# A change to a kernel

A Trainium2 kernel in raw Bass. Each change is traced through the code before it is run; then its result is given, and at the end why.

## The inputs

From the reference program:

~~~python
D_MODEL = 1024
BATCH = 1
SEQ = 512
DEPTH = 2
N_MIXERS = 4
F32 = jnp.float32
ROPE_THETA = 10000.0
DEEPNORM_ALPHA = (2.0 * DEPTH) ** 0.25
DEEPNORM_BETA = (8.0 * DEPTH) ** -0.25
LN_EPS = 1e-5
NEG_INF = -1e30
D_FF = ((8 * D_MODEL + 3 * 256 - 1) // (3 * 256)) * 256
RWKV_HEAD_DIM = 64
RWKV_HEADS = D_MODEL // RWKV_HEAD_DIM
RWKV_LORA_DECAY = 64
RWKV_LORA_ICLR = 64
RWKV_LORA_GATE = 128
RWKV_GN_EPS = 64e-5
GDN_HEAD_DIM = 128
GDN_HEADS = D_MODEL // GDN_HEAD_DIM
GDN_CONV = 4
GDN_CHUNK = 64
GDN_QKV = 3 * GDN_HEADS * GDN_HEAD_DIM
GDN_PROJ = 4 * GDN_HEADS * GDN_HEAD_DIM + 2 * GDN_HEADS
DIFF_HEADS = 8
DIFF_HEAD_DIM = D_MODEL // (2 * DIFF_HEADS)
ATTN_Q_BLOCK = 128
SWA_HEAD_DIM = 64
SWA_Q_HEADS = D_MODEL // SWA_HEAD_DIM
SWA_KV_HEADS = SWA_Q_HEADS // 8
SWA_WINDOW = 128
SWA_QKV = (SWA_Q_HEADS + 2 * SWA_KV_HEADS) * SWA_HEAD_DIM
N_MIXERS_2 = 2
SSD_D_INNER = 2 * D_MODEL
SSD_HEAD_DIM = 64
SSD_N_HEADS = SSD_D_INNER // SSD_HEAD_DIM
SSD_N_GROUPS = 4
def setup_inputs(seed=0):
    out = dict(first_inputs(seed))
    for name, value in second_inputs(seed + 1).items():
        if name != "x":
            out[name + "_2"] = value
    return out
def setup_inputs(seed=0):
    import zlib
    import numpy as np
    out = dict(_drawn_inputs(seed))
    spreads = {}
    factors = {'rwkv_w1': 5.496,
     'rwkv_w2': 5.271,
     'rwkv_a0': 3.896,
     'rwkv_gn_g': 6.497,
     'rwkv_gn_b': 7.539,
     'gdn_norm_g': 6.526,
     'ssd_conv_b_2': 3.652,
     'ssd_d_2': 8.0,
     'ssd_norm_w_2': 4.989,
     'moe_b_router_group_2': 8.0,
     'moe_b_router_expert_2': 8.0}
    for name, (base, spread) in spreads.items():
        noise = np.random.default_rng([zlib.crc32(name.encode()), seed]).standard_normal(out[name].shape)
        drawn = base * np.exp(spread * noise) if base else spread * noise
        out[name] = jnp.asarray(drawn.astype(out[name].dtype))
    for name, factor in factors.items():
        out[name] = (out[name] * factor).astype(out[name].dtype)
    return out
~~~

## The kernel

This version passes the check below. Parts that the changes do not touch are left out, as marked.

~~~python
import concourse.bass as bass
import numpy as np
from concourse import mybir
from concourse.alu_op_type import AluOpType as ALU
from contextlib import ExitStack
F32 = mybir.dt.float32
I32 = mybir.dt.int32
U32 = mybir.dt.uint32
ACT = mybir.ActivationFunctionType
AX = mybir.AxisListType
P = 128
T = 512
D = 1024
TT = T // P
DK = D // P
BANK = 512
# ... lines 17 to 32 left out
    def sb(self, name, shape, dt=F32):
        return self.stack.enter_context(self.nc.sbuf_tensor(f"{self.name}_{name}", shape, dt))
    def ps(self, name, shape, dt=F32):
        return self.stack.enter_context(self.nc.psum_tensor(f"{self.name}_{name}", shape, dt))
# ... lines 37 to 67 left out
    def __init__(self, k, st, ring, shape, space=None):
        self.count, self.ahead, self.need = ring, k.ahead, k.ahead.total
# ... lines 70 to 72 left out
        self.first = k.ahead.view([P] + shape)
# ... lines 74 to 104 left out
        last = nc.tensor.matmul(out, lhsT, rhs, start=(i == 0), stop=(i == len(pairs) - 1))
# ... lines 106 to 111 left out
class Ada:
    CW = 512
    CHUNKS = 6 * D // CW
    ROW = (4, 5, 10, 11)
    def __init__(self, nc, k, st, ada_w, ada_b, ga_dram, chunks, sums, per=4):
        self.nc, self.k, self.ga_dram, self.chunks, self.sums = nc, k, ga_dram, chunks, sums
        self.half = self.CW // 2
# ... lines 119 to 126 left out
        self.acc_done, self.summed, self.taken, self.stored = (st.sem("ada_acc_done"), st.sem("ada_summed"), st.sem("ada_taken"),
                                                               st.sem("ada_stored"))
# ... lines 129 to 145 left out
    def part(self, dve, at):
        nc = self.nc
        n, i = at // self.parts, at % self.parts
        if i == 0:
            dve.wait_ge(self.bias_in, 16 * (n + 1))
            if n:
                dve.wait_ge(self.summed, n)
        dve.wait_ge(self.loaded[at % 2], 16 * (at // 2 + 1))
        for q in range(self.per):
            kt = i * self.per + q
            ins = nc.vector.scalar_tensor_tensor(self.acc[:, :], self.ring[:, at % 2, q, :], self.k.cond[:, kt:kt + 1],
                                                 self.acc[:, :] if kt else self.bias[:, :], ALU.mult, ALU.add)
            if kt < DK - 1:
                ins.then_inc(self.step_done, 1)
                self.steps += 1
                dve.wait_ge(self.step_done, self.steps)
            else:
                ins.then_inc(self.acc_done, 1)
                dve.wait_ge(self.acc_done, n + 1)
        dve.sem_inc(self.freed, 1)
# ... lines 166 to 181 left out
    def scalar(self, act, n):
# ... lines 183 to 194 left out
        else:
            part = (c // 6) * 2 + (c % 6) // 2
# ... lines 197 to 202 left out
    ps = st.ps("ada_sums", [P, BANK])
    return [ps[:, i * BANK // 2:(i + 1) * BANK // 2] for i in range(2)]
def start_stage(nc, k, tables, x, low_rank, ada_w, ada_b, turn):
    CW, N, HALF = Ada.CW, 4, 6
    parts = (slice(0, HALF), slice(HALF, DK))
    scale, shift = turn
    with Stage(nc, "const") as st:
# ... lines 210 to 212 left out
        turned, xt, sums = st.ps("turned", [P, len(tables), BANK]), st.ps("xt", [P, 2, BANK]), st.ps("sums", [P, 2, BANK])
# ... lines 214 to 218 left out
        zeroed, bias_in, step_done, acc_done, summed, taken = (st.sem("zeroed"), st.sem("bias_in"), st.sem("acc_step"), st.sem("acc_done"),
# ... lines 220 to 374 left out
class Norm:
# ... lines 376 to 391 left out
        V, g, b = self.nc.vector, self.k.cold[:, 0, self.at, :], self.k.cold[:, 1, self.at, :]
# ... lines 393 to 401 left out
    def vector_tile(self, step, tt, ys, ready=None, ps=None):
# ... lines 403 to 461 left out
        for tt in range(TT):
# ... lines 463 to 472 left out
    def take(self, act, tt, ps):
        if self.turn is None:
            return
        act.wait_ge(self.cols_done, 1)
        act.wait_ge(self.turned, tt + 1)
        for d in range(self.by_act(tt)):
            last = act.activation(self.k.ut[:, d, 1 + tt * P:1 + (tt + 1) * P], ps[:, d // 4, (d % 4) * P:(d % 4 + 1) * P],
                                  ACT.Identity, bias=self.cols[:, 1, d:d + 1], scale=self.cols[:, 0, d:d + 1])
        last.then_inc(self.taken_a, 1)
# ... lines 482 to 492 left out
        for tt in range(TT):
# ... lines 494 to 497 left out
def project_norm_stage(nc, k, name, h, n_k, w, ga_row, ln_g, ln_b, turn, out, at, ahead=True, follow=False, router=None):
    RING, PER = 4, 2
    loads = n_k // PER
    HEAD = max(1 if ahead else 0, loads - RING)
    with Stage(nc, name) as st:
# ... lines 503 to 507 left out
        rows_in, used, made, dstep = st.sem("rows_in"), st.sem("used"), st.sem("made"), st.sem("dve_step")
        logits_made, logits_kept = st.sem("logits_made"), st.sem("logits_kept")
        logits = y[:, 0, 1, 0:2 * Router.N].rearrange("p (t n) -> p t n", t=2)
        wv = w.rearrange("(k p) n -> p k n", p=P)
        with nc.Block() as block:
# ... lines 513 to 524 left out
            def _(pe):
                def products(n, tt, halves=(0, 1)):
                    for q in range(PER):
                        kk = n * PER + q
# ... lines 529 to 593 left out
class Seven:
    BANKS, KH = 7, DK // 2
    P1, P5, P6, P7, P4 = range(5)
    def __init__(self, nc, k, st, name, width, fold=None):
        self.nc, self.k, self.width = nc, k, width
        self.fold = fold if fold is not None else (lambda ap: ap)
        self.ps = st.ps("seven", [P, self.BANKS, BANK])
        self.p1, self.u2, self.u3 = (st.sb(f"seven_{n}", [P, 2, width]) for n in ("p1", "u2", "u3"))
        self.once_done, self.sums_done, self.made = st.sem("once_done"), st.sem("sums_done"), st.sem("seven_made")
# ... lines 603 to 645 left out
    def first(self, act, n):
# ... lines 647 to 654 left out
        V, f, u2, u3 = self.nc.vector, self.fold, self.u2[:, n % 2, :], self.u3[:, n % 2, :]
# ... lines 656 to 706 left out
class SevenTokens(Seven):
    CW = 256
# ... lines 709 to 715 left out
        for half in range(2):
# ... lines 717 to 724 left out
        V, s, x = self.nc.vector, self.s, self.x
# ... lines 726 to 748 left out
def ffn_stages(nc, k, l, w_in, w_out, ga_row, ln_g, ln_b, turn, out, ada_args):
    CW, RING = 256, 3
# ... lines 751 to 755 left out
            both, act_out = st.sb("both", [P, 2, 2, T]), st.sb("act_out", [P, 2, T])
# ... lines 757 to 828 left out
def inverse_stage(nc, k, name, lt, n_items):
    LEVELS = 7
    W = 4 * P
    with Stage(nc, name) as st:
# ... lines 833 to 836 left out
        tt_ = st.sb("tt", [P, 2, W])
        px, pz, pzt = st.ps("px", [P, 2, BANK]), st.ps("pz", [P, 2, BANK]), st.ps("pzt", [P, 2, BANK])
        src_in, masked, x_made, x_taken = st.sem("src_in"), st.sem("masked"), st.sem("x_made"), st.sem("x_taken")
        z_made, zt_made, t_joined, joined = st.sem("z_made"), st.sem("zt_made"), st.sem("t_joined"), st.sem("joined")
        N = n_items // 2
# ... lines 842 to 916 left out
def rwkv_stages(nc, k, p, x, ga_row, ln_g, ln_b, gn_g_row, gn_b_row, turn, out, ada_args):
    with Stage(nc, "rwkv") as outer:
# ... lines 919 to 924 left out
        with Stage(nc, "rwkv_proj") as st:
            CW, RING, BANKS = 256, 2, 5
# ... lines 927 to 939 left out
            ps = st.ps("ps", [P, BANKS, BANK])
            norm, bon = st.ps("norm", [P, 2, BANK]), st.ps("bon", [P, TT, RWKV_HEADS])
            loaded = [st.sem(f"loaded{i}") for i in range(RING)]
            mixed, made, taken, dstep = st.sem("mixed"), st.sem("made"), st.sem("taken"), st.sem("dve_step")
# ... lines 944 to 1117 left out
        with Stage(nc, "rwkv_rec") as st:
            ITEMS, GR, LEVELS, HB = NC * 4, 4, 7, P // 2
            W = 4 * HB
            N, PHASES = ITEMS // 2, 7
# ... lines 1122 to 1136 left out
            px, pzt, ps = st.ps("px", [P, 2, BANK]), st.ps("pzt", [P, 2, BANK]), st.ps("ps", [P, 4, BANK])
# ... lines 1138 to 1165 left out
            with nc.Block() as block:
# ... lines 1167 to 1221 left out
                def _(pe):
# ... lines 1223 to 1320 left out
                    def slot(i, q):
                        if i:
                            scan(*item(i, q))
                        elif q == 9:
                            pe.wait_ge(s["rows_in"], 32)
                            pe.wait_ge(s["mixed"], DK)
                            accumulate(nc, ps[:, C_, :], [(g1[:, kk, :], mix[:, kk, :]) for kk in range(DK)]).then_inc(s["glow_made"], 1)
                        elif q == 13:
                            ada.tensor(pe, 0)
                        else:
                            keep_busy(nc, k, spare, 3)
# ... lines 1332 to 1383 left out
                def _(act):
                    def take_turned(c):
                        act.wait_ge(s["turn_made"], c + 1)
                        for half in range(2):
                            last = act.activation(bh[:, half * 4:half * 4 + 4, chunk(c)],
                                                  ps[:, A + half, :].rearrange("p (d t) -> p d t", d=4), ACT.Copy)
                        last.then_inc(s["turn_taken"], 1)
# ... lines 1391 to 1412 left out
                    def slot(i, q):
                        if i:
                            scan(*item(i, q))
                        elif q == 9:
                            act.wait_ge(s["glow_made"], 1)
                            act.activation(sg[:, :], ps[:, C_, :], ACT.Sigmoid).then_inc(s["sg_done"], 1)
                        elif q == 13:
                            ada.scalar(act, 0)
# ... lines 1421 to 1433 left out
                def _(dve):
# ... lines 1435 to 1523 left out
                    def slot(i, q):
                        if i:
                            scan(*item(i, q))
                        elif q < 8:
                            mixes(q)
                        elif q < 12:
                            ada.part(dve, q - 8)
# ... lines 1531 to 1538 left out
                    for i in range(N + 1):
                        for lv in range(LEVELS):
# ... lines 1541 to 1549 left out
                            for h in range(2 if i < N and lv else 0):
                                if lv < LEVELS - 1:
                                    dve.wait_ge(s["z_made"], 10 * i + 2 * (lv - 1) + h + 1)
                                    nc.vector.tensor_tensor(t[:, h, :], t[:, h, :], px[:, h, 0:W], ALU.add).then_inc(s["t_joined"], 1)
# ... lines 1554 to 1585 left out
def transpose_stage(nc, k, name, jobs):
    with Stage(nc, name) as st:
        ps = st.ps("ps", [P, 4, BANK])
        made, taken_a, taken_d = st.sem("made"), st.sem("taken_by_act"), st.sem("taken_by_dve")
        with nc.Block() as block:
            @block.tensor
            def _(pe):
                for n, (srcs, _) in enumerate(jobs):
# ... lines 1594 to 1597 left out
                    last.then_inc(made, 1)
            @block.scalar
            def _(act):
                for n in range(0, len(jobs), 2):
                    act.wait_ge(made, n + 1)
                    act.activation(jobs[n][1], ps[:, n % 4, :].rearrange("p (a t) -> p a t", a=4), ACT.Copy).then_inc(taken_a, 1)
            @block.vector
            def _(dve):
                for n in range(1, len(jobs), 2):
                    dve.wait_ge(made, n + 1)
                    nc.vector.tensor_copy(jobs[n][1], ps[:, n % 4, :].rearrange("p (a t) -> p a t", a=4)).then_inc(taken_d, 1)
def gdn_stages(nc, k, a, ga_row, ln_g, ln_b, turn, out):
    H, HW = GDN_HEADS, P
    w_in = a["gdn_w_in"][0]
    with Stage(nc, "gdn") as outer:
# ... lines 1613 to 1617 left out
        with Stage(nc, "gdn_proj") as st:
            CW, RING, BANKS = 256, 2, 5
# ... lines 1620 to 1629 left out
            ps, norm = st.ps("ps", [P, BANKS, BANK]), st.ps("norm", [P, 2, BANK])
# ... lines 1631 to 1637 left out
            with nc.Block() as block:
                @block.sync
                def _(sp):
                    sp.dma_start(small[:, :, :], small_w.rearrange("(k p) n -> p k n", p=P)).then_inc(s["small_in"], 16)
                    for n in range(len(w)):
                        if ring.reused(n) is not None:
                            sp.wait_ge(s["made"], 2 * (ring.reused(n) + 1))
# ... lines 1645 to 1658 left out
                def _(pe):
                    for g_ in range(GROUPS):
# ... lines 1661 to 1682 left out
                        last.then_inc(s["made"], 1)
                        if g_ == 1:
                            pe.wait_ge(s["small_in"], 16)
                            accumulate(nc, norm[0:2 * H, 0, :], [(small[:, kk, :], k.ut[:, kk, 1:T + 1]) for kk in range(DK)]).then_inc(s["small_across"], 1)
# ... lines 1687 to 1708 left out
                def _(act):
# ... lines 1710 to 1718 left out
                    def units(n):
                        act.wait_ge(s["norm_done"], n + 1)
                        act.activation(root_of(n), norm[:, n % 2, :], ACT.Copy, bias=1e-6).then_inc(s["norm_taken"], 1)
                        if n % H == H - 1:
                            act.wait_ge(s["norm_taken"], n + 1)
                            for m in range(n - H + 1, n + 1):
                                act.activation(root_of(m), root_of(m), ACT.Sqrt).then_inc(s["root_done"], 1)
                    def turned(h):
                        act.wait_ge(s["turn_made"], h + 1)
                        act.activation(v[:, :, h * P:(h + 1) * P], norm[:, h % 2, :].rearrange("p (t n) -> p t n", t=TT), ACT.Copy).then_inc(s["turn_taken"], 1)
                    for g_ in range(GROUPS + 1):
                        if g_ < GROUPS:
                            act.wait_ge(s["made"], g_ + 1)
                        if g_ < N_FEAT:
                            if g_ >= 2:
                                act.wait_ge(s["conv_done"], g_ - 1)
                            act.activation(raw[:, g_ % 2, CONV - 1:], ps[:, g_ % BANKS, :], ACT.Copy).then_inc(s["raw_done"], 1)
# ... lines 1736 to 1751 left out
                def _(dve):
# ... lines 1753 to 1784 left out
                    first = H + 4
# ... lines 1786 to 1796 left out
        with Stage(nc, "gdn_rec") as st:
            ITEMS, LEVELS, HB, PHASES = NC * 2, 7, P // 2, 7
            N, W = ITEMS // 2, 4 * HB
# ... lines 1800 to 1811 left out
            px, pzt, ps = st.ps("px", [P, 2, BANK]), st.ps("pzt", [P, 2, BANK]), st.ps("ps", [P, 4, 4, P])
# ... lines 1813 to 1824 left out
            with nc.Block() as block:
# ... lines 1826 to 1830 left out
                def _(pool):
# ... lines 1832 to 1834 left out
                    for i in range(N):
                        for lv in range(LEVELS - 1):
                            for h in range(2):
# ... lines 1838 to 1848 left out
                                if lv == 1:
                                    part = at[:, 2 * i + h, :, :]
                                    nc.gpsimd.tensor_tensor(part, part, k.causal[:, 1:2, :].to_broadcast([P, 4, P]), ALU.mult).then_inc(s["at_masked"], 1)
                @block.tensor
                def _(pe):
# ... lines 1854 to 1915 left out
                    def slot(i, q):
                        if i:
                            scan(*item(i, q))
                        elif q % PHASES == 1:
                            pe.wait_ge(s["low_taken"], 2 + q // PHASES)
                            low(2 + q // PHASES)
                        elif q in (0, 2):
                            keep_busy(nc, k, pzt[:, 0, W:W + P], 3)
# ... lines 1924 to 1975 left out
                def _(act):
# ... lines 1977 to 1979 left out
                    def take_turned(c):
                        act.wait_ge(s["turn_made"], c + 1)
                        for half in range(2):
                            last = act.activation(yt[:, half * 4:half * 4 + 4, chunk(c)], ps[:, A + half, :, :], ACT.Copy)
                        last.then_inc(s["turn_taken"], 1)
# ... lines 1985 to 1987 left out
                    def scan(n, phase):
# ... lines 1989 to 2007 left out
                        if phase == 5:
                            act.wait_ge(s["u_made"], n + 1)
                            act.activation(u[:, :, :], ps[:, D_, :, :], ACT.Copy).then_inc(s["u_taken"], 1)
                        if phase == 6 and n >= 2 and n % 2 == 0:
                            root((n - 2) // 2)
                    def slot(i, q):
                        if i:
                            scan(*item(i, q))
                        elif q % PHASES == 1:
                            decay(2 + q // PHASES)
                    for n in range(2):
                        decay(n)
                    for i in range(N + 1):
                        for lv in range(LEVELS):
                            for h in range(2 if lv and i < N else 0):
                                act.wait_ge(s["x_made"], i * 2 * LEVELS + 2 * lv + h + 1)
                                rows_ = slice(0, P) if lv < LEVELS - 1 else blocks[1]
                                act.activation(lx[rows_, h, :], px[rows_, h, 0:W], ACT.Copy).then_inc(s["x_taken"], 1)
# ... lines 2026 to 2031 left out
                def _(dve):
# ... lines 2033 to 2105 left out
                    def slot(i, q):
                        if i:
                            scan(*item(i, q))
                        elif q % PHASES == 1:
                            arguments(2 + q // PHASES)
                        elif q % PHASES == 2:
                            take_low(2 + q // PHASES)
                    for b in blocks:
                        nc.vector.tensor_copy(level[b, :, :], k.level[b, 0:LEVELS - 1, b]).then_inc(s["compact"], 1)
                        nc.vector.tensor_copy(eye[b, :], k.ident[b, b]).then_inc(s["compact"], 1)
# ... lines 2116 to 2120 left out
                    for i in range(N + 1):
                        for lv in range(LEVELS):
                            n = i * 2 * LEVELS + 2 * lv
                            if i < N and lv == 0:
                                for h in range(2):
# ... lines 2126 to 2128 left out
                                    nc.vector.tensor_tensor(q4(t[:, h, :]), identity, q4(px[:, h, 0:W]), ALU.add).then_inc(s["t_joined"], 1)
                                    nc.vector.tensor_tensor(q4(tt_[:, h, :]), identity, q4(ltm[:, h, 0, :]), ALU.add).then_inc(s["joined"], 1)
                            slot(i, 2 * lv)
                            for h in range(2 if i < N and lv else 0):
                                if lv < LEVELS - 1:
                                    dve.wait_ge(s["z_made"], 10 * i + 2 * (lv - 1) + h + 1)
                                    nc.vector.tensor_tensor(t[:, h, :], t[:, h, :], px[:, h, 0:W], ALU.add).then_inc(s["t_joined"], 1)
# ... lines 2136 to 2151 left out
SSD_HEADS, SSD_GROUPS, SSD_INNER = 32, 4, 2048
SSD_EPS = 1e-5
B_NORM_W = CONV * QKV_TILES
def ssd_stages(nc, k, a, ln_g, ln_b, turn, out):
    H, G, E, N, HP = SSD_HEADS, SSD_GROUPS, SSD_HEADS // SSD_GROUPS, P, 64
# ... lines 2157 to 2160 left out
    with Stage(nc, "ssd") as outer:
        z = outer.sb("z", [P, TT, SSD_INNER])
        with Stage(nc, "ssd_mix") as mix:
            feat, xdt, bt = mix.sb("feat", [P, N_FEAT, T]), mix.sb("xdt", [P, TT, SSD_INNER]), mix.sb("bt", [P, TT, G * N])
            dt, da, cs, e_cs, e_rest, e_last = (mix.sb(n, [P, TT, H]) for n in ("dt", "da", "cs", "e_cs", "e_rest", "e_last"))
            with Stage(nc, "ssd_proj") as st:
                CW, RING, BANKS = 256, 2, 5
                first = SSD_INNER
# ... lines 2169 to 2178 left out
                ps, turned = st.ps("ps", [P, BANKS, BANK]), st.ps("turned", [P, 2, BANK])
# ... lines 2180 to 2184 left out
                with nc.Block() as block:
                    @block.sync
                    def _(sp):
                        sp.dma_start(small[:, :, :], small_w.rearrange("(k p) n -> p k n", p=P)).then_inc(s["small_in"], 16)
                        for n in range(len(w)):
                            if ring.reused(n) is not None:
                                sp.wait_ge(s["made"], 2 * (ring.reused(n) + 1))
# ... lines 2192 to 2207 left out
                    def _(pe):
                        for g_ in range(GROUPS):
# ... lines 2210 to 2231 left out
                            last.then_inc(s["made"], 1)
                            if g_ == 1:
                                pe.wait_ge(s["small_in"], 16)
                                accumulate(nc, turned[0:H, 0, :], [(small[:, kk, :], k.ut[:, kk, 1:T + 1]) for kk in range(DK)]).then_inc(s["small_across"], 1)
# ... lines 2236 to 2252 left out
                    def _(act):
# ... lines 2254 to 2260 left out
                        for g_ in range(GROUPS):
                            act.wait_ge(s["made"], g_ + 1)
                            if g_ < N_FEAT:
                                if g_ >= 2:
                                    act.wait_ge(s["conv_done"], g_ - 1)
                                act.activation(raw[:, g_ % 2, CONV - 1:], ps[:, g_ % BANKS, :], ACT.Copy).then_inc(s["raw_done"], 1)
# ... lines 2267 to 2278 left out
                            if X_TILES <= m < TURNS:
                                act.wait_ge(s["turn_made"], m + 1)
                                act.activation(bt[:, :, (m - X_TILES) * N:(m - X_TILES + 1) * N], turned[:, m % 2, :].rearrange("p (t n) -> p t n", t=TT),
                                               ACT.Copy).then_inc(s["b_taken"], 1)
                    @block.vector
                    def _(dve):
# ... lines 2285 to 2288 left out
                        for half in range(2):
                            part = slice(half * 64, (half + 1) * 64)
                            nc.vector.tensor_copy(d_col[part, 0:X_TILES], by_head[part, :, half]).then_inc(s["d_done"], 1)
# ... lines 2292 to 2507 left out
class Turned:
    def __init__(self, tile):
        self.tile = tile
    def __getitem__(self, key):
        _, kk, t = key
# ... lines 2513 to 2518 left out
def attention_stages(nc, k, a, ln_g, ln_b, turn, out):
    R, G, H = STRIDE, ATT_GROUPS, ATT_HEADS
    HB = H * ATT_HD
    w_qkv = a["attn_w_qkv_2"][0]
    with Stage(nc, "att") as outer:
# ... lines 2524 to 2526 left out
        with Stage(nc, "att_tok") as tk:
            qk = tk.sb("qk", [P, R, G, 2, HB])
            cos, sin = tk.sb("cos", [P, R, ROPE_HALF]), tk.sb("sin", [P, R, ROPE_HALF])
            with Stage(nc, "att_proj") as st:
                RING, CB, CW = 2, 3 * G, SevenTokens.CW
# ... lines 2532 to 2554 left out
                with nc.Block() as block:
                    @block.sync
                    def _(sp):
# ... lines 2558 to 2561 left out
                        for n in range(PIECES):
                            if ring.reused(n) is not None:
                                sp.wait_ge(seven.made, 7 * (ring.reused(n) + 1))
# ... lines 2565 to 2643 left out
        with Stage(nc, "att_core") as st:
# ... lines 2645 to 2660 left out
            with nc.Block() as block:
# ... lines 2662 to 2718 left out
                def _(act):
# ... lines 2720 to 2725 left out
                    def take_turned(n):
                        b = n % 2
                        act.wait_ge(s["t_made"], n + 1)
                        if n >= 2:
                            act.wait_ge(s["o_made"], n - 1)
                        act.activation(pt[:, b, 0:4, :], pst[:, 0, :].rearrange("p (a t) -> p a t", a=4), ACT.Copy)
                        act.activation(pt[:, b, 4:6, :], pst[:, 1, 0:2 * P].rearrange("p (a t) -> p a t", a=2), ACT.Copy).then_inc(s["t_taken"], 1)
# ... lines 2733 to 2739 left out
                def _(dve):
# ... lines 2741 to 2747 left out
                    def first(n):
# ... lines 2749 to 2779 left out
MOE_GROUPS, MOE_PER, MOE_EXPERTS, MOE_HIDDEN = 4, 8, 32, 512
SLOTS = 64
ASSIGN = 2 * T
FIRST = 32
MORE = ASSIGN // SLOTS
MAX_BLOCKS = FIRST + MORE
ROUNDS = T // SLOTS
def moe_stages(nc, k, a, l, turn, out):
    E, HID, HK = MOE_EXPERTS, MOE_HIDDEN, MOE_HIDDEN // P
    G, PER = MOE_GROUPS, MOE_PER
    HALF = D // 2
    y_rows = k.y_rows[l]
    with Stage(nc, f"moe{l}") as outer:
# ... lines 2793 to 2796 left out
        wg, wd = outer.sb("wg", [P, 2, 2, DK, HID]), outer.sb("wd", [P, 2, HK, D])
# ... lines 2798 to 2801 left out
        def slot(n):
            return n % 2, n // 2
# ... lines 2804 to 2815 left out
        with Stage(nc, f"experts{l}") as st:
            HH = HID // 2
            HM = HH // P
            QUARTER = DK // 2
            PAIRS, WRITTEN = FIRST // 2 - 1, FIRST - 1
            ODD = WRITTEN // 2
# ... lines 2822 to 2835 left out
            before, rank = st.sb("before", [P, TT, E]), st.sb("rank", [P, TT, E])
            pos, picked = st.sb("pos", [P, TT, E]), st.sb("picked", [P, 2, TT, E])
            late, early, place = st.sb("late", [P, TT, E]), st.sb("early", [P, E]), st.sb("place", [P, E])
            ew, gw = st.sb("ew", [P, TT]), st.sb("gw", [P, TT])
            key = st.sb("key", [P, TT, 2])
# ... lines 2841 to 2858 stand in the diff
            def blocks_end(eng):
                eng.wait_ge(s["info_done"], 1)
                return eng.value_load(info[0:1, B:B + 1], min_val=FIRST, max_val=B)
            with nc.Block() as block:
                @block.sync
                def _(sp):
# ... lines 2865 to 2871 left out
                    for n in range(2):
                        w, _ = slot(n)
# ... lines 2874 to 2876 left out
                    for n in range(2, WRITTEN):
                        load(one_of(n), *slot(n))
                    end = blocks_end(sp)
                    with sp.Fori(WRITTEN, end) as it:
                        e = sp.value_load(info[0:1, bass.ds(it, 1)], min_val=0, max_val=E - 1)
# ... lines 2882 to 2922 stand in the diff
                            pe.wait_ge(s["y_taken"], n)
                        for kk in range(HK):
# ... lines 2925 to 2932 stand in the diff
                        last = k.router.logits(nc, plg[:, tt, :], tt)
                    last.then_inc(s["logits_made"], 1)
# ... lines 2935 to 2950 stand in the diff
                        act.wait_ge(gate_made[b], use + 1)
                        if hs_free is not None:
                            act.wait_ge(s["h_done"], hs_free)
                        act.activation(hs[:, b, :], pg[:, b, 0, 0:HH], ACT.Silu).then_inc(s["silu_done"], 1)
                        act.wait_ge(y_made[b], use + 1)
                        if not fresh:
                            act.wait_ge(stored[b], 32 * use)
                        act.activation(yb[:, b, :], py[:, :], ACT.Copy).then_inc(s["y_taken"], 1)
                        act.wait_ge(s["y_taken"], n + 1)
# ... lines 2960 to 2965 stand in the diff
                    act.activation(ew[:, :], ew[:, :], ACT.Exp).then_inc(s["exp_done"], 1)
                    for n in range(WRITTEN):
                        one(n, n % 2, n // 2, n - 1 if n >= 2 else None, n < 2)
                    end = blocks_end(act)
                    with act.Fori(WRITTEN, end) as it:
                        one(it, 1, it - (WRITTEN - ODD), it)
                @block.gpsimd
                def _(pool):
                    nc.gpsimd.iota(io[:, :], pattern=[[1, E]], base=0, channel_multiplier=0, allow_small_or_imprecise_dtypes=True).then_inc(s["iota_done"], 1)
                    nc.gpsimd.iota(iom[:, :], pattern=[[1, PER]], base=-64, channel_multiplier=0, allow_small_or_imprecise_dtypes=True).then_inc(s["iota_done"], 1)
                    nc.gpsimd.iota(near[:, :], pattern=[[1, SLOTS]], base=-FAR, channel_multiplier=0,
# ... lines 2977 to 2980 left out
                    odd_blocks = pool.value_load(info[0:1, B + 1:B + 2], min_val=FIRST - (WRITTEN - ODD), max_val=B - (WRITTEN - ODD))
                    pool.wait_ge(stored[0], 32 * (WRITTEN - ODD))
                    pool.wait_ge(stored[1], 32 * odd_blocks)
                @block.vector
                def _(dve):
                    step = Chain(dve, s["dve_step"])
                    V = nc.vector
                    def select(p, q, first=False):
                        if not first:
                            dve.wait_ge(s["moved"], p - 1)
                            dve.wait_ge(s["sel_done"], p)
                        V.tensor_tensor(hit[:, :, :, :], yf[:, :, :].unsqueeze(3).to_broadcast([P, 2, TT, P]),
                                        seat[:, :].rearrange("p (j t n) -> p j t n", j=1, t=1).to_broadcast([P, 2, TT, P]),
                                        ALU.is_equal).then_inc(s["hit_done"], 1)
                        dve.wait_ge(s["hit_done"], p)
                        V.tensor_tensor(sel[:, q, :, :], hit[:, 0, :, :], hit[:, 1, :, :], ALU.add).then_inc(s["sel_done"], 1)
                        V.tensor_scalar(yf[:, :, :], yf[:, :, :], -float(P), None, ALU.add).then_inc(s["moved"], 1)
                    def select_block(n, q):
                        dve.wait_ge(s["moved"], n - PAIRS - 1)
                        dve.wait_ge(s["sel_done"], n - PAIRS)
                        V.tensor_tensor(hit[:, :, :, 0:SLOTS], yf[:, :, :].unsqueeze(3).to_broadcast([P, 2, TT, SLOTS]),
                                        seat[:, 0:SLOTS].rearrange("p (j t n) -> p j t n", j=1, t=1).to_broadcast([P, 2, TT, SLOTS]),
                                        ALU.is_equal).then_inc(s["hit_done"], 1)
# ... lines 3004 to 3018 stand in the diff
                        V.tensor_tensor(h[:, b, :], hs[:, b, :], pg[:, b, 1, 0:HH], ALU.mult).then_inc(s["h_done"], 1)
                        dve.wait_ge(s["ht_made"], n + 1)
                        V.tensor_copy(ht[:, b, :, :, :].rearrange("p m a s -> p m (a s)"), ph[:, :, :]).then_inc(s["ht_taken"], 1)
                    def blocks_beyond():
# ... lines 3023 to 3031 left out
                        step(V.tensor_scalar(rowf[:, :], rowf[:, :], -float(WRITTEN - ODD), None, ALU.add))
                        V.tensor_copy(info[:, B + 1:B + 2], rowf[:, :]).then_inc(s["info_done"], 1)
                    dve.wait_ge(s["iota_done"], 3)
                    step(V.tensor_scalar(limit[:, :], io[:, 0:ROUNDS], float(SLOTS), None, ALU.mult))
                    step(V.tensor_scalar(early[:, :], io[:, :], float(SLOTS), None, ALU.mult))
# ... lines 3037 to 3039 left out
                    dve.wait_ge(s["logits_made"], 1)
# ... lines 3041 to 3067 left out
                    for tt in range(1, TT):
                        step(V.tensor_tensor(before[:, tt, :], before[:, tt - 1, :], pct[:, tt - 1, :], ALU.add))
                    dve.wait_ge(s["counted"], 2)
                    step(V.tensor_tensor(rank[:, :, :], before[:, :, :], prk[:, :, :], ALU.add))
                    step(V.scalar_tensor_tensor(key[:, :, :], m[:, :, 0:2], -float(FAR), rank[:, :, 0:2], ALU.mult, ALU.add))
                    V.tensor_tensor(sel[:, 0, :, :].rearrange("p t (b n) -> p t b n", b=2), key[:, :, :].unsqueeze(3).to_broadcast([P, TT, 2, SLOTS]),
                                    near[:, :].rearrange("p (t b n) -> p t b n", t=1, b=1).to_broadcast([P, TT, 2, SLOTS]),
                                    ALU.is_equal).then_inc(s["sel_done"], 1)
                    step(V.tensor_tensor(cnt[:, :], before[:, TT - 1, :], pct[:, TT - 1, :], ALU.add))
                    step(V.tensor_tensor(cmp_[:, :, :], cnt[:, :].unsqueeze(2).to_broadcast([P, E, ROUNDS]),
                                         limit[:, :].rearrange("p (a r) -> p a r", a=1).to_broadcast([P, E, ROUNDS]), ALU.is_gt))
                    step(V.tensor_reduce(nblk[:, :], cmp_[:, :, :], AX.X, ALU.add))
                    step(V.tensor_scalar(nblk[:, :], nblk[:, :], -1.0, 0.0, ALU.add, ALU.max))
                    step(V.tensor_tensor_scan(bend[:, :], k.ones[:, 0:E], nblk[:, :], 0.0, ALU.mult, ALU.add))
# ... lines 3082 to 3093 stand in the diff
                    dve.wait_ge(s["seat_done"], 1)
                    step(V.tensor_copy(yi[:, :, :], yf[:, :, :].rearrange("p j t -> p t j")))
                    step(V.tensor_scalar(yf[:, :, :], yf[:, :, :], -float(P), None, ALU.add))
                    select(1, 1, True)
                    dve.wait_ge(s["exp_done"], 2)
                    step(V.tensor_reduce(gw[:, :], eg[:, :, :], AX.X, ALU.add))
                    step(V.tensor_scalar(tmp[:, :], ew[:, :], 1.0, ALPHA, ALU.add, ALU.mult))
                    step(V.tensor_tensor(gw[:, :], gw[:, :], tmp[:, :], ALU.mult))
                    step(V.reciprocal(gates[:, :, 0], gw[:, :]))
                    step(V.tensor_tensor(gates[:, :, 1], gates[:, :, 0], ew[:, :], ALU.mult))
# ... lines 3104 to 3111 stand in the diff
                            select_block(*{2 * PAIRS - 4: (2 * PAIRS, 1), 2 * PAIRS - 2: (2 * PAIRS + 1, 0), 2 * PAIRS - 1: (2 * PAIRS + 2, 1)}[n])
# ... lines 3113 to 3120 stand in the diff
            norm = Norm(nc, k, st, None, g, b, turn, out, LAYERS * 2 + 2 * l + 1)
            norm.by_act = lambda tt: DK if tt < TT - 2 else DK // 2
            norm.cut = lambda tt: 3 * D // 4 if tt == TT - 1 else BANK
            norm.plain, norm.eps = turn is not None, LN_EPS / ALPHA ** 2
            yg = st.sb("yg", [P, TT, 2, D])
            ps = st.ps("turned", [P, 2, 2, BANK])
            rows_in, dstep = st.sem("rows_in"), st.sem("dve_step")
            got = [st.sem(f"got{tt}") for tt in range(TT)]
            with nc.Block() as block:
# ... lines 3130 to 3148 left out
                def _(pe):
                    for tt in range(TT if turn is not None else 0):
# ... lines 3151 to 3154 left out
                def _(act):
                    for tt in range(TT):
                        norm.scalar_root(act, tt)
                        if 0 < tt < TT - 1:
                            norm.take(act, tt - 1, ps[:, (tt - 1) % 2, :, :])
                        norm.scalar_scaled(act, tt)
                    for tt in (TT - 2, TT - 1):
                        norm.take(act, tt, ps[:, tt % 2, :, :])
                @block.vector
                def _(dve):
# ... lines 3165 to 3174 left out
                    for tt in range(TT):
                        for h in range(2):
                            step(nc.vector.bn_stats(norm.stats[:, tt, h, :], k.x[:, tt, h * BANK:(h + 1) * BANK]))
# ... lines 3178 to 3190 left out
def program(nc, a, out):
# ... lines 3192 to 3194 left out
    with Stage(nc, "kept") as kept, ExitStack() as stack:
        sb = lambda name, shape, dt=F32: stack.enter_context(nc.sbuf_tensor(name, shape, dt))
# ... lines 3197 to 3199 left out
        k.ut = sb("ut", [P, DK, T + 1])
        k.ident, k.ones, k.per_head = sb("ident", [P, P]), sb("ones", [P, P]), sb("per_head", [P, P])
# ... lines 3202 to 3212 left out
        k.ahead = Ahead(sb("ahead", [P, 2 * D]), kept.sem("ahead_in"), pieces)
# ... lines 3214 to 3239 left out
class Router:
    COUNT, N = 64, MOE_GROUPS + MOE_EXPERTS
# ... lines 3242 to 3273 left out
~~~

## The check

Each version is built for the chip and then run in the instruction-level simulator with its race detector on. The run must end, and the outputs must be finite and agree with the reference within bounds. A version can fail by a data race, a semaphore race, a deadlock, NaN or inf, wrong values, a read of memory that it has not written, or a refusal by the build. The simulator fills memory that was never written with NaN and refuses most reads of bytes that still belong to an earlier tile.

## Change 1, to the kernel above

~~~diff
--- before.py
+++ after.py
@@ -2841,18 +2841,18 @@
             seat = st.sb("seat", [P, P])
             near = st.sb("near", [P, SLOTS])
             hit, sel = st.sb("hit", [P, 2, TT, P]), st.sb("sel", [P, 2, TT, P])
-            xg, xt = st.sb("xg", [P, HALF]), st.sb("xt", [P, 2, DK, SLOTS])
+            xt = st.sb("xt", [P, 2, DK, P])
+            by_row = k.ut[:, :, :].rearrange("p d t -> p (d t)")[:, 0:TT * D].rearrange("p (t h m n) -> p t h m n", t=TT, h=2, m=QUARTER)
             yb = st.sb("yb", [P, 2, HALF])
             hs, h, ht = st.sb("hs", [P, 2, HH]), st.sb("h", [P, 2, HH]), st.sb("ht", [P, 2, HM, 2, SLOTS])
             wide, be = st.sb("wide", [P, MORE, E]), st.sb("be", [P, MORE])
             rowf = st.sb("rowf", [P, 1])
-            pxg, px, pg, ph, py = (st.ps("pxg", [P, HALF]), st.ps("px", [P, QUARTER, P]), st.ps("pg", [P, 2, 2, BANK]),
-                                   st.ps("ph", [P, HM, P]), st.ps("py", [P, HALF]))
+            px, pg, ph, py = st.ps("px", [P, DK, P]), st.ps("pg", [P, 2, 2, BANK]), st.ps("ph", [P, HM, P]), st.ps("py", [P, HALF])
             plg = py[:, 0:TT * (G + E)].rearrange("p (t n) -> p t n", t=TT)
-            pct, prk = (ap[:, 0, :].rearrange("p (t e) -> p t e", t=TT) for ap in (px, ph))
+            pct, prk = (ap.rearrange("p (t e) -> p t e", t=TT) for ap in (py[:, 0:P], ph[:, 0, :]))
             stored = [st.sem(f"stored{b}") for b in range(2)]
             names = ("logits_made", "iota_done", "exp_asked", "exp_done", "m_done", "counted", "seat_done", "dve_step",
-                     "hit_done", "sel_done", "moved", "gathered", "xg_taken", "xt_made", "xt_taken",
+                     "hit_done", "sel_done", "moved", "sorted", "xt_made", "xt_taken",
                      "silu_done", "h_done", "ht_made", "ht_taken", "y_taken", "info_done")
             s = {n: st.sem(n) for n in names}
             gate_made, gu_made, y_made = ([st.sem(f"{n}{w}") for w in range(2)] for n in ("gate_made", "gu_made", "y_made"))
@@ -2882,41 +2882,32 @@
                         load(bass.ds(e, 1), 1, it - (WRITTEN - ODD))
                 @block.tensor
                 def _(pe):
-                    def gather(n, selected, b, q, part, first=False):
-                        if part == 0:
+                    def units(half, m, selected, q, width, taken):
+                        if selected is not None:
                             pe.wait_ge(s["sel_done"], selected)
-                            if not first:
-                                pe.wait_ge(s["xg_taken"], n)
-                        for tt in range(part * TT // 2, (part + 1) * TT // 2):
-                            for half in range(2):
-                                last = nc.tensor.matmul(pxg[half * SLOTS:(half + 1) * SLOTS, :], sel[:, q, tt, b * SLOTS:(b + 1) * SLOTS],
-                                                        k.x[:, tt, half * HALF:(half + 1) * HALF], start=(tt == 0), stop=(tt == TT - 1))
-                        if part == 1:
-                            last.then_inc(s["gathered"], 1)
-                    def turn_rows(n, first=False):
-                        pe.wait_ge(s["xg_taken"], n + 1)
-                        if not first:
-                            pe.wait_ge(s["xt_taken"], n)
-                        for m in range(QUARTER):
-                            last = nc.tensor.transpose(px[:, m, :], xg[:, m:HALF:QUARTER], k.ident[:, :])
-                        last.then_inc(s["xt_made"], 1)
-                    def one(n, b, w, use, ahead=None, first=False):
-                        pe.wait_ge(s["xt_taken"], n + 1)
+                        if taken is not None:
+                            pe.wait_ge(s["xt_taken"], taken)
+                        for kk in range(half * QUARTER + m, half * QUARTER + m + 2):
+                            for tt in range(TT):
+                                last = nc.tensor.matmul(px[:, kk, 0:width], by_row[:, tt, half, kk % QUARTER, :], sel[:, q, tt, 0:width],
+                                                        start=(tt == 0), stop=(tt == TT - 1))
+                        if m == 2:
+                            last.then_inc(s["xt_made"], 1)
+                    def one(n, b, w, use, q, seat_at, taken, ahead, first=False):
+                        pe.wait_ge(s["xt_taken"], taken)
                         for side in range(2):
                             pe.wait_ge((gate_in, up_in)[side][w], 16 * use + 16)
                             for kk in range(DK):
                                 for ch in range(2):
-                                    last = nc.tensor.matmul(pg[ch * SLOTS:(ch + 1) * SLOTS, b, side, 0:HH], xt[:, b, kk, :],
+                                    last = nc.tensor.matmul(pg[ch * SLOTS:(ch + 1) * SLOTS, b, side, 0:HH], xt[:, q, kk, seat_at:seat_at + SLOTS],
                                                             gate_up(w, side)[:, kk, ch * HH:(ch + 1) * HH], start=(kk == 0), stop=(kk == DK - 1))
                             last.then_inc((gate_made, gu_made)[side][w], 1)
-                        if ahead is not None:
-                            gather(n + 1, *ahead, 0)
+                        ahead(0)
                         pe.wait_ge(s["h_done"], n + 1)
                         for m in range(HM):
                             last = nc.tensor.transpose(ph[:, m, :], h[:, b, m:HH:HM], k.ident[:, :])
                         last.then_inc(s["ht_made"], 1)
-                        if ahead is not None:
-                            gather(n + 1, *ahead, 1)
+                        ahead(1)
                         pe.wait_ge(s["ht_taken"], n + 1)
                         pe.wait_ge(down_in[w], 16 * use + 16)
                         if not first:
@@ -2925,8 +2916,6 @@
                             for half in range(2):
                                 last = nc.tensor.matmul(py[half * SLOTS:(half + 1) * SLOTS, :], ht[:, b, kk % HM, kk // HM, :],
                                                         down(w)[:, kk, half * HALF:(half + 1) * HALF], start=(kk == 0), stop=(kk == HK - 1))
-                            if kk == HK // 2 - 1 and ahead is not None:
-                                turn_rows(n + 1)
                         last.then_inc(y_made[w], 1)
                     k.router.wait(pe, l)
                     for tt in range(2, TT):
@@ -2935,16 +2924,25 @@
                     pe.wait_ge(s["m_done"], 1)
                     nc.tensor.matmul(pct[:, :, :], k.ones[:, :], m[:, :, :], start=True, stop=True).then_inc(s["counted"], 1)
                     nc.tensor.matmul(prk[:, :, :], k.causal[:, 0, :], m[:, :, :], start=True, stop=True).then_inc(s["counted"], 1)
-                    for part in range(2):
-                        gather(0, 1, 0, 0, part, True)
-                    turn_rows(0, True)
+                    pe.wait_ge(s["sorted"], TT)
+                    for half in range(2):
+                        for m_ in (0, 2):
+                            units(half, m_, 1, 0, P, None)
+                    def pair_ahead(p, half):
+                        width = P if p < PAIRS else SLOTS
+                        return lambda part: units(half, 2 * part, p + 1, p % 2, width, 2 * p + half - 1)
+                    def block_ahead(n, q):
+                        def part(half):
+                            for m_ in (0, 2):
+                                units(half, m_, n - PAIRS + 1, q, SLOTS, 2 * n - (2 * PAIRS + 1) + half)
+                        return part
                     for n in range(WRITTEN):
-                        m_ = n + 1
-                        ahead = (m_ // 2 + 1, m_ % 2, m_ // 2 % 2) if m_ < 2 * PAIRS else (m_ - PAIRS + 1, 0, 1 - m_ % 2)
-                        one(n, n % 2, *slot(n), ahead, n == 0)
+                        p, half = n // 2, n % 2
+                        ahead = pair_ahead(p + 1, half) if p < PAIRS else block_ahead(n + 1, 0)
+                        one(n, n % 2, *slot(n), p % 2, half * SLOTS, 2 * p + 2, ahead, n == 0)
                     end = blocks_end(pe)
                     with pe.Fori(WRITTEN, end) as it:
-                        one(it, 1, 1, it - (WRITTEN - ODD), (it - PAIRS + 2, 0, 1))
+                        one(it, 1, 1, it - (WRITTEN - ODD), 1, 0, 2 * it - (2 * PAIRS - 2), block_ahead(it + 1, 1))
                 @block.scalar
                 def _(act):
                     def one(n, b, use, hs_free=None, fresh=False):
@@ -2960,6 +2958,9 @@
                         for half in range(2):
                             act.dma_start(y_rows[bass.ds(n * SLOTS, SLOTS), half * HALF:(half + 1) * HALF],
                                           yb[half * SLOTS:(half + 1) * SLOTS, b, :]).then_inc(stored[b], 16)
+                    act.wait_ge(s["logits_made"], 1)
+                    for tt in range(TT):
+                        act.activation(by_row[:, tt, :, :, :], k.x[:, tt, :].rearrange("p (h n m) -> p h m n", h=2, m=QUARTER), ACT.Copy).then_inc(s["sorted"], 1)
                     act.wait_ge(s["exp_asked"], 1)
                     act.activation(eg[:, :, :], eg[:, :, :], ACT.Exp).then_inc(s["exp_done"], 1)
                     act.wait_ge(s["exp_asked"], 2)
@@ -3004,15 +3005,10 @@
                         dve.wait_ge(s["hit_done"], n - PAIRS)
                         V.tensor_tensor(sel[:, q, :, 0:SLOTS], hit[:, 0, :, 0:SLOTS], hit[:, 1, :, 0:SLOTS], ALU.add).then_inc(s["sel_done"], 1)
                         V.tensor_scalar(yf[:, :, :], yf[:, :, :], -float(SLOTS), None, ALU.add).then_inc(s["moved"], 1)
-                    def take_rows(n, first=False):
-                        dve.wait_ge(s["gathered"], n + 1)
-                        if not first:
-                            dve.wait_ge(s["xt_made"], n)
-                        V.tensor_copy(xg[:, :], pxg[:, :]).then_inc(s["xg_taken"], 1)
-                    def take_turned(n, b):
-                        dve.wait_ge(s["xt_made"], n + 1)
-                        V.tensor_copy(xt[:, b, :, :].rearrange("p (h m) s -> p m h s", h=2),
-                                      px[:, :, :].rearrange("p m (h s) -> p m h s", h=2)).then_inc(s["xt_taken"], 1)
+                    def take(half, q, width, made):
+                        dve.wait_ge(s["xt_made"], made)
+                        V.tensor_copy(xt[:, q, half * QUARTER:(half + 1) * QUARTER, 0:width],
+                                      px[:, half * QUARTER:(half + 1) * QUARTER, 0:width]).then_inc(s["xt_taken"], 1)
                     def one(n, b, use):
                         dve.wait_ge(s["silu_done"], n + 1)
                         dve.wait_ge(gu_made[b], use + 1)
@@ -3082,12 +3078,12 @@
                     step(V.tensor_tensor(bstart[:, :], bend[:, :], nblk[:, :], ALU.subtract))
                     step(V.tensor_scalar(place[:, :], bstart[:, :], float(SLOTS), float((FIRST - 1) * SLOTS), ALU.mult, ALU.add))
                     step(V.tensor_tensor(place[:, :], place[:, :], early[:, :], ALU.subtract))
-                    take_rows(0, True)
+                    take(0, 0, P, 1)
                     step(V.tensor_scalar(late[:, :, :], rank[:, :, :], float(SLOTS), None, ALU.is_ge))
                     step(V.tensor_tensor(late[:, :, :], late[:, :, :], row(place[:, :], E), ALU.mult))
                     step(V.tensor_tensor(late[:, :, :], late[:, :, :], row(early[:, :], E), ALU.add))
                     step(V.tensor_tensor(pos[:, :, :], rank[:, :, :], late[:, :, :], ALU.add))
-                    take_turned(0, 0)
+                    take(1, 0, P, 2)
                     for j in range(2):
                         step(V.tensor_tensor(picked[:, j, :, :], pos[:, :, :], mj[:, j, :, :], ALU.mult))
                     step(V.tensor_reduce(yf[:, :, :], picked[:, :, :, :], AX.X, ALU.add))
@@ -3104,8 +3100,12 @@
                     blocks_beyond()
                     for n in range(WRITTEN):
                         one(n, n % 2, n // 2)
-                        take_rows(n + 1)
-                        take_turned(n + 1, (n + 1) % 2)
+                        p, half = n // 2 + 1, n % 2
+                        if p <= PAIRS:
+                            take(half, p % 2, P if p < PAIRS else SLOTS, 2 * p + half + 1)
+                        else:
+                            for half in range(2):
+                                take(half, 1, SLOTS, 2 * n - (2 * PAIRS - 3) + half)
                         if n % 2 == 0 and n // 2 + 2 < PAIRS:
                             select(n // 2 + 2, n // 2 % 2)
                         elif n >= 2 * PAIRS - 4 and n != 2 * PAIRS - 3 and n < 2 * PAIRS:
@@ -3113,8 +3113,8 @@
                     end = blocks_end(dve)
                     with dve.Fori(WRITTEN, end) as it:
                         one(it, 1, it - (WRITTEN - ODD))
-                        take_rows(it + 1)
-                        take_turned(it + 1, 1)
+                        for half in range(2):
+                            take(half, 1, SLOTS, 2 * it - (2 * PAIRS - 3) + half)
                         select_block(it + 2, 1)
         with Stage(nc, f"merge{l}") as st:
             g, b = st.sb("g", [P, D]), st.sb("b", [P, D])
~~~

### Trace

1. The hunks in order.
 - Allocation: `xg` and `pxg` go. `xt` becomes [P,2,DK,P]. `by_row` is a view on the first 4096 of the 4104 words of `k.ut`. `px` becomes [P,8,128], two banks. `pct` moves from `px` to `py[:, 0:P]`. `sorted` replaces `gathered` and `xg_taken`.
 - PE: `units` replaces `gather` and `turn_rows`, `one` takes new arguments, and the prologue and loops change.
 - ACT: four copies into `by_row`.
 - DVE: `take` replaces `take_rows` and `take_turned`, in the prologue, the static loop and the Fori.

2. Constants: SLOTS 64, PAIRS 15, WRITTEN 31, ODD 15, QUARTER 4, HH 256, HM 2. PSUM bytes per partition were 2048+2048+8192+1024+2048 and are now 4096+8192+1024+2048, the same 15360. `px[:, 0:4, :]` is exactly 2 KiB and so is `px[:, 4:8, :]`, so half 0 and half 1 lie in different banks. SBUF grows by 4 KiB for `xt` and shrinks by 2 KiB for `xg`, net 2 KiB; the total cannot be formed from the printed lines.

3. Is the value layout kept? The ACT copy uses `"p (h n m) -> p h m n"`, so `by_row[token, tt, h, m, n]` is x[token, 512h+4n+m]. The matmul with lhsT `by_row[:, tt, half, kk % QUARTER, :]` ([128 tokens, 128]) and rhs `sel[:, q, tt, 0:width]` puts feature 512h+4n+m on partition n at kk = 4h+m. The old path transposed `xg[:, m:HALF:QUARTER]`, column 4n+m, and stored it at (h m). The order matches the weights. The ACT operands have a partition dim and three free dims, with fp32 in SBUF. The PE operands are in SBUF and the output is in PSUM, which are legal places.

4. Do groups sharing a bank damage each other? In `units` each kk runs tt = 0..3 with start at 0 and stop at 3 before the next kk begins. The Trainium skill's PSUM page says that a starting matmul clears the bits of the whole bank but not the data. The earlier kk is complete by then, so nothing is lost. With `width` 64, columns 64..127 keep old data, and `take` reads only `0:width`.

5. Who else uses `k.ut`? The router's logits for tiles 2 and 3 may read it; its body is left out. ACT first waits `logits_made` 1, carried by the last logits matmul, and PE matmuls complete in program order. PE reads `by_row` only after `pe.wait_ge(s["sorted"], TT)`, with the four increments on the copies themselves, so the count of 4 needs all of them. `by_row` also covers column 0 of each d row, which `Norm.take` does not rewrite (`1 + tt * P`). Visible ssd readers use `1:T + 1`. Whether a stage after a moe reads column 0 stands in omitted lines; no printed line does.

6. `pct` over `py`: `plg` occupies `py[:, 0:144]`, and the counting matmul overwrites 0..127 after `m_done`. Could DVE still read `plg` then? Lines 3041 to 3067 are left out. The printed lines give `m_done` as the only guard, and m derives from logits, which shows that some reads precede it but not all. Tiles 0 and 1 come from an earlier stage (`range(2, TT)` here), so a joining copy to SBUF right after `logits_made` would be natural, but it is unseen. This stays a residual risk. Later, the `cnt` step reads `pct` before DVE reaches `one(0)`, and the first down product waits `ht_taken` 1 from there, so that side is ordered. `prk` in `ph` is likewise read before `h_done` 1.

7. Prologue counts. `units` increments only at m = 2: half 0 gives `xt_made` 1 and half 1 gives 2. DVE runs `take(0, 0, P, 1)` and `take(1, 0, P, 2)`, so `xt_taken` is 2. `one(0)` waits 2p+2 = 2. The needed `sel_done` 1 comes from the `key`/`near` comparison, issued before `take(0, ...)`. ACT sorts before waiting `exp_asked`, and its wait needs only PE. No cycle appears.

8. First trips.
 - n=0: `pair_ahead(1, 0)` waits `sel_done` 2 (from `select(1, 1, True)`) and `xt_taken` 2+0-1 = 1, the take of pair 0's half 0. It makes `xt_made` 3, and DVE takes with 2·1+0+1 = 3.
 - n=1: half 1 waits `xt_taken` 2, makes 4, and is taken at 4.
 - n=2: `one` waits `xt_taken` 4. `ahead` waits `sel_done` 3, raised by `select(2, 0)` at the end of DVE's n=0.

 In general, the take of (p, half) is number 2p+half+1, and the wait before rewriting that bank is 2p+half-1, its previous take. No bank is written while DVE reads it.

9. Middle trip, n=24 (p=12). PE builds pair 13, half 0, waiting `sel_done` 14 and `xt_taken` 25, and gives `xt_made` 27. DVE takes at 2·13+1 = 27, then `select(14, 0)` overwrites `sel[:, 0]`, last read for pair 12, whose `xt_made` 26 was awaited at n=23. `select(13, 1)` had run at n=22 and raised `sel_done` to 14.

10. Does DVE overwrite `xt` too early? Pair p goes into slot p%2 at n = 2p-2 and 2p-1, over pair p-2, read by blocks 2p-4 and 2p-3. `one(n)` on DVE waits `gu_made` of block 2p-2 first, and PE completes in order, so those reads have ended.

11. Change from pairs to blocks.
 - n=26: `select_block(30, 1)` waits `sel_done` 15 and raises it to 16. It overwrites `sel[:, 1]` of pair 13, whose `xt_made` 28 was awaited at n=25.
 - n=28: PE runs `pair_ahead(15, 0)` with q 1, width 64 and `sel_done` 16, giving `xt_made` 31. DVE takes 31, then `select_block(31, 0)` gives 17, over pair 14, whose count 30 was awaited at n=27.
 - n=29: half 1 gives 32. DVE takes 32 before `select_block(32, 1)` replaces `sel[:, 1]` and gives 18.

12. n=30: p=15 is not below PAIRS, so `block_ahead(31, 0)` waits `sel_done` 17 and `xt_taken` 62-31 = 31, then 32. It makes 33 and 34, which DVE awaits as 60-27 = 33 and 34. `take` writes `xt[:, 1, :, 0:64]`, just read by block 30. DVE's `one(30)` waited `gu_made[0]` at 16, so the reads are over.

13. Fori. it=31: PE waits `xt_taken` 62-28 = 34 and reads slot 1, seat 0. `block_ahead(32, 1)` waits `sel_done` 18 and `xt_taken` 33 and 34, and makes 35 and 36. DVE awaits 62-27 = 35 and 36, then `select_block(33, 1)` waits 18 and gives 19. it=32 asks `sel_done` 19, `xt_taken` 36 in `one`, and 35 and 36 in `block_ahead(33, 1)`. Each trip adds two to both counters. The last trip's surplus units have a matching take, so nothing is left pending.

14. Deadlock inside a trip: PE issues the gate/up products, `ahead(0)`, the h transposes, then `ahead(1)`, and only then waits `ht_taken`. DVE issues h, the ht copy, then `take`. `ahead` needs only takes and selections of earlier trips. Names: `units` has its own m, the outer loops use `m_`, so the mask `m` in the counting matmuls stays bound. Register arithmetic such as `2 * it` has the form of `16 * use + 16`.

15. Weighing: every printed count, bank and slot closes. The riskiest new access is the overwrite of `k.ut` by `by_row`, closed against router reads by `act.wait_ge(s["logits_made"], 1)` and toward PE by the `sorted` wait. The unseen remainder is a late read of `plg` under `pct`, column 0 of `k.ut`, and the space total. The forecast is a pass.

Verdict before the run: it passes the check (chance of passing: 84 in 100).

### Result

The version passed the check. It also gave the right result on a Trainium2 chip.

## Why change 1 passed

A near version failed with a data race:

~~~text
PsumBankConflict: PSUM bank conflict (core 0): PE WRITE(experts0_px) and the earlier DVE READ(experts0_px) both use PSUM bank 0, partitions 0-31, and nothing orders them: the earlier instruction is DVE instruction #2264 and engine PE is only synchronized with DVE instructions through #2263.
Prior Instruction I-22285 : DVE TensorTensor out=[dt.float32@experts0_cnt_set:[[32, 128], [1, 32]]] in=[dt.float32@experts0_before_set+96:[[128, 128], [1, 32]], dt.float32@experts0_px_set+96:[[1024, 128], [1, 32]]] op=AluOpType.add  update:S[experts0_dve_step]++1
[cut]
~~~

From that version to this one:

~~~diff
--- before.py
+++ after.py
@@ -2850,5 +2850,5 @@
             px, pg, ph, py = st.ps("px", [P, DK, P]), st.ps("pg", [P, 2, 2, BANK]), st.ps("ph", [P, HM, P]), st.ps("py", [P, HALF])
             plg = py[:, 0:TT * (G + E)].rearrange("p (t n) -> p t n", t=TT)
-            pct, prk = (ap[:, 0, :].rearrange("p (t e) -> p t e", t=TT) for ap in (px, ph))
+            pct, prk = (ap.rearrange("p (t e) -> p t e", t=TT) for ap in (py[:, 0:P], ph[:, 0, :]))
             stored = [st.sem(f"stored{b}") for b in range(2)]
             names = ("logits_made", "iota_done", "exp_asked", "exp_done", "m_done", "counted", "seat_done", "dve_step",
~~~

The easiest place to break was the bank that holds `pct`. `units` now writes `px` directly and first waits only for `sel_done` 1 and `sorted`. On DVE the increment to `sel_done` 1 is issued before the `cnt` step, `V.tensor_tensor(cnt[:, :], before[:, TT - 1, :], pct[:, TT - 1, :], ALU.add)`. No wait holds the first `units` behind that read.

The near version kept `pct` in `px`. Its message names PE writing `experts0_px` in bank 0 against DVE #2264, the `cnt` add, with PE synchronized only through #2263. #2263 is likely the `sel_done` comparison.

Here `py[:, 0:P]` moves `pct` out of that bank. The first later write to `py` is the down product of block 0. It follows `pe.wait_ge(s["ht_taken"], n + 1)`, an increment DVE makes in `one(0)`, after `cnt`, whose `step` is awaited.

In the kernel before the change, `pct` in `px` was safe: `turn_rows` waited `xg_taken` 1, which `take_rows(0, True)` raised after `cnt`.

The rule is that two engines on one bank and quadrant must be ordered. It comes from the message and the Trainium skill's PSUM page.

The trace in hindsight. The forecast was right. Step 6 decided it: `cnt` reads `pct` before DVE reaches `one(0)`, and the first down product waits `ht_taken` 1. It did not say why `px` would have failed, and step 15 ranked `k.ut` as riskier. The later counts hold, such as 33 and 34 at n=30, and 35 and 36 at it=31.

The pass settles, for the build and the simulator, the doubts that rested on left-out lines: late reads of `plg` under `pct` (step 6), column 0 of `k.ut` (step 5) and the SBUF total (step 2). The chip run gave the right result as well.

To carry over. When a change drops a staging copy, so that a PSUM bank is rewritten after an earlier wait, list every small tensor that shares the bank and check that its last read comes before the increment the new writer waits for.
